# A change to a kernel

A Trainium2 kernel in raw Bass. Each change is traced through the code before it is run; then its result is given, and at the end why.

## The inputs

From the reference program:

~~~python
D_MODEL = 1024
BATCH = 1
SEQ = 512
DEPTH = 2
DEC_BATCH = 1
DEC_SEQ = 64
PAST_LEN = 1024
CHUNK = 64
N_MIXERS = 2
N_A = (DEPTH + 1) // 2
N_B = DEPTH // 2
SGU_CHUNK = 128
D_SGU = 2 * D_MODEL
SGU_GROUP_DIM = 128
SGU_GROUPS = D_SGU // SGU_GROUP_DIM
N_HEADS = 16
Q_LORA = 384
KV_LORA = 256
NOPE_DIM = 64
ROPE_DIM = 32
V_DIM = 64
QK_DIM = NOPE_DIM + ROPE_DIM
ATTN_SCALE = 1.0 / math.sqrt(QK_DIM)
ROPE_BASE = 10000.0
Q_BLOCK = 128
D_FF = 4 * D_MODEL
EPS = 1e-6
NEG_INF = -1e30
kernel_name = 'streaming_sgu_mla_hybrid_step'
_drawn_inputs = setup_inputs
def setup_inputs(seed: int = 0) -> dict:
    key = jax.random.key(seed)
    ks = jax.random.split(key, 24)
    def nrm(k, shape, scale):
        return jax.random.normal(k, shape, jnp.float32) * scale
    def gain(k, shape):
        return 1.0 + 0.1 * jax.random.normal(k, shape, jnp.float32)
    return {
        'x_prompt': nrm(ks[0], (BATCH, SEQ, D_MODEL), 1.0),
        'x_sample': nrm(ks[1], (DEC_BATCH, DEC_SEQ, D_MODEL), 1.0),
        'cache_kv_latent': nrm(ks[2], (N_B, DEC_BATCH, PAST_LEN, KV_LORA), 1.0),
        'cache_k_rope': nrm(ks[3], (N_B, DEC_BATCH, PAST_LEN, ROPE_DIM), 1.0),
        'mix_norm_g': gain(ks[4], (DEPTH, D_MODEL)),
        'mlp_norm_g': gain(ks[5], (DEPTH, D_MODEL)),
        'sgu_w_in': nrm(ks[6], (N_A, D_MODEL, 2 * D_SGU), D_MODEL ** -0.5),
        'sgu_norm_g': gain(ks[7], (N_A, D_SGU)),
        'sgu_w_s': nrm(ks[8], (N_A, SGU_GROUPS, SGU_CHUNK, SGU_CHUNK), 0.5 * SGU_CHUNK ** -0.5),
        'sgu_b_s': gain(ks[9], (N_A, SGU_GROUPS, SGU_CHUNK)),
        'sgu_w_out': nrm(ks[10], (N_A, D_SGU, D_MODEL), D_SGU ** -0.5),
        'mla_w_in': nrm(ks[11], (N_B, D_MODEL, Q_LORA + KV_LORA + ROPE_DIM), D_MODEL ** -0.5),
        'mla_q_norm_g': gain(ks[12], (N_B, Q_LORA)),
        'mla_kv_norm_g': gain(ks[13], (N_B, KV_LORA)),
        'mla_w_uq': nrm(ks[14], (N_B, Q_LORA, N_HEADS * QK_DIM), Q_LORA ** -0.5),
        'mla_w_ukv': nrm(ks[15], (N_B, KV_LORA, N_HEADS * (NOPE_DIM + V_DIM)), KV_LORA ** -0.5),
        'mla_q_nope_g': gain(ks[16], (N_B, NOPE_DIM)),
        'mla_q_rope_g': gain(ks[17], (N_B, ROPE_DIM)),
        'mla_k_nope_g': gain(ks[18], (N_B, NOPE_DIM)),
        'mla_k_rope_g': gain(ks[19], (N_B, ROPE_DIM)),
        'mla_w_o': nrm(ks[20], (N_B, N_HEADS * V_DIM, D_MODEL), (N_HEADS * V_DIM) ** -0.5),
        'mlp_w_up': nrm(ks[21], (DEPTH, D_MODEL, D_FF), D_MODEL ** -0.5),
        'mlp_w_down': nrm(ks[22], (DEPTH, D_FF, D_MODEL), D_FF ** -0.5),
    }
def setup_inputs(seed=0):
    import zlib
    import numpy as np
    out = dict(_drawn_inputs(seed))
    spreads = {}
    factors = {'cache_k_rope': 3.539,
     'mla_q_norm_g': 8.0,
     'mla_q_nope_g': 8.0,
     'mla_q_rope_g': 8.0,
     'mla_k_nope_g': 8.0}
    for name, (base, spread) in spreads.items():
        noise = np.random.default_rng([zlib.crc32(name.encode()), seed]).standard_normal(out[name].shape)
        drawn = base * np.exp(spread * noise) if base else spread * noise
        out[name] = jnp.asarray(drawn.astype(out[name].dtype))
    for name, factor in factors.items():
        out[name] = (out[name] * factor).astype(out[name].dtype)
    return out
~~~

## The kernel

This version passes the check below. Parts that the changes do not touch are left out, as marked.

~~~python
from contextlib import ExitStack
import numpy as np
import concourse.bass as bass
from concourse import mybir
F32 = mybir.dt.float32
F32R = mybir.dt.float32r
ALU = mybir.AluOpType
ACT = mybir.ActivationFunctionType
AX_X = mybir.AxisListType.X
P = 128
D = 1024
KD = D // P
SEQ, DEC, PAST = 512, 64, 1024
T = SEQ + DEC
TH = T // 2
NT = 5
# ... lines 17 to 21 left out
HEADS, NOPE, ROPE, VD = 16, 64, 32, 64
QK = NOPE + ROPE
QL, KL = 384, 256
KEYS = SEQ + PAST + DEC
# ... lines 26 to 30 left out
HG = 4
# ... lines 32 to 44 left out
PAIRS = 4
# ... lines 46 to 66 left out
PIECES, PV = [], []
# ... lines 68 to 75 left out
NP, NV = len(PIECES), len(PV)
# ... lines 77 to 141 left out
def build_trunk(nc, xt, gains, stream, ws, bs, sgu_gcol, sgu_grow, cache_ct, cache_krt, lat_g, q_nope_g,
                q_rope_g, k_nope_g, rope_cs, mask_rows, out_x, out_kv, out_kr, out_v):
    with ExitStack() as ctx:
# ... lines 145 to 160 left out
        kT = place("kT", [P, HG, KEYS], F32, a_at)
# ... lines 162 to 200 left out
        sq_sum = scratch("sq_sum", [P, T])
        act_t = scratch("act_t", [P, 2, T])
# ... lines 203 to 246 left out
        ps = ctx.enter_context(nc.psum_tensor("ps", [P, 8, 512], F32))
# ... lines 248 to 258 left out
        unit_done = sem_of("unit_done")
# ... lines 260 to 271 left out
        x_sq = sem_of("x_sq")
        first_sq = sem_of("first_sq")
        first_sq_added = sem_of("first_sq_added")
        sq_added = sem_of("sq_added")
# ... lines 276 to 307 left out
        lat_turned = sem_of("lat_turned")
        lat_hi = sem_of("lat_hi")
        lat_split = sem_of("lat_split")
        kr_turned = sem_of("kr_turned")
        kr_set = sem_of("kr_set")
# ... lines 313 to 388 left out
        def sample_at(pair, kt):
            if pair == 0:
                return kt * P
            return DEC + kt * P if kt < 8 else 0
# ... lines 393 to 399 stand in the diff
            if n == 0:
                return [(side[:, 0:DEC], SEQ, T)]
            if n == 1:
                return [(bank, 0, SEQ)]
            if n == 2:
                return [(side[:, 0:DEC], SEQ, T), (side[:, P:2 * P], 0, P)]
            return [(bank[:, P:SEQ], P, SEQ)]
        def latent_target(L):
            t = L % NT
# ... lines 409 to 411 left out
        def take_piece(eng, copy, p, g, piece_set):
            item, tiles = PIECES[p]
            w = len(tiles) * P
            eng.wait_ge(piece_turned, g * NP + (p + 1))
            if p >= DEEP:
                eng.wait_ge(pv_done, g * NV + (pv_of(p - DEEP) + 1))
            copy(turned[:, p % DEEP, 0:w], ps[:, PIECE_BANK + p % RING, 0:w]).then_inc(piece_set, 1)
# ... lines 419 to 424 left out
        def _(sp):
# ... lines 426 to 429 left out
            def plain(first, end, lows):
                for unit in range(first, end):
                    sp.wait_ge(split_lo, unit - first + lows + 1)
                    sp.dma_start(raw[:, unit % SLOTS, :], stream[unit]).then_inc(raw_loaded[unit % SLOTS], 16)
            def quarter(q, unit0, low0, dve_low0, last):
                for j in range(4, 12):
                    sp.wait_ge(split_lo, q * Q_LOW + (low0 - 4 + j - 3))
                    sp.dma_start(raw[:, j % SLOTS, :], stream[q * 16 + (unit0 + j)]).then_inc(raw_loaded[j % SLOTS], 16)
                for j in range(12, 16 if last else 20):
                    i = (j - 12) // 2
                    sp.wait_ge(split_lo, q * Q_LOW + (low0 + 4 + (i + 1) * len(POOL_LOW)))
                    sp.wait_ge(low_set, q * Q_DVE_LOW + (dve_low0 + (i + 1) * len(DVE_LOW)))
                    sp.dma_start(raw[:, j % SLOTS, :], stream[q * 16 + (unit0 + j)]).then_inc(raw_loaded[j % SLOTS], 16)
# ... lines 443 to 449 left out
        def _(pool):
# ... lines 451 to 462 left out
            def split(u, n, i, first=False, done_shift=0, high_shift=0):
                if not first:
# ... lines 465 to 467 left out
                    pool.wait_ge(unit_done, units)
                pool.wait_ge(raw_loaded[u], 16 if first else loads)
                nc.gpsimd.tensor_scalar(w_hi[:, u, :], raw[:, u, :], 1.0, 0.0, ALU.mult, ALU.add).then_inc(split_hi, 1)
# ... lines 471 to 475 left out
            nc.gpsimd.tensor_scalar(w_hi[:, 0, left], raw[:, 0, left], 1.0, 0.0, ALU.mult, ALU.add).then_inc(first_half, 1)
# ... lines 477 to 479 left out
            nc.gpsimd.tensor_scalar(w_hi[:, 0, right], raw[:, 0, right], 1.0, 0.0, ALU.mult, ALU.add).then_inc(split_hi, 1)
# ... lines 481 to 483 left out
            for u in range(1, SLOTS):
                split(u, u, 0, first=True)
            LATER = dict(done_shift=D_IN - U_IN, high_shift=-(U_IN - U_MLP0))
            with pool.Fori(1, U_MLP0 // SLOTS + 1, 1) as i:
                for u in range(SLOTS):
                    split(u, i * SLOTS + u, i)
            def low_unit(j, cast):
                u = j % SLOTS
# ... lines 492 to 510 stand in the diff
            def rope_products(tiles, rows):
                n = tiles.stop - tiles.start
                part = q_tok[0:rows, tiles, :, NOPE:QK]
                a, b = rope_a[0:rows, tiles], rope_b[0:rows, tiles]
                def table(which, lo, hi):
                    return cs_q[0:rows, which, tiles, lo:hi].unsqueeze(2).broadcast_to([rows, n, HG, hi - lo])
                h = ROPE // 2
                nc.gpsimd.tensor_tensor(a, part, table(0, 0, ROPE), ALU.mult).then_inc(q_step, 1)
                nc.gpsimd.tensor_tensor(b[:, :, :, 0:h], part[:, :, :, h:ROPE], table(1, 0, h),
# ... lines 520 to 522 left out
            with pool.Fori(0, NG, 1) as g:
# ... lines 524 to 531 left out
                for steps, tiles, rows in ((8, slice(0, 4), P), (11, slice(4, 5), DEC)):
                    rope_products(tiles, rows)
                    pool.wait_ge(q_step, g * 11 + steps)
                    nc.gpsimd.tensor_tensor(q_tok[0:rows, tiles, :, NOPE:QK], rope_a[0:rows, tiles],
                                            rope_b[0:rows, tiles], ALU.add).then_inc(q_ready, 1)
# ... lines 537 to 553 left out
        def _(pe):
# ... lines 555 to 559 left out
            def feature_tile(u, f, n, operand, ready, count, middle=None):
# ... lines 561 to 574 left out
                last.then_inc(unit_done, 1)
            H = (h_hi, h_lo)
            HID = (hid_hi, hid_lo)
            def norm_sums(s):
                if s == 0:
                    pe.wait_ge(first_sq_added, 2 * KD)
                else:
                    pe.wait_ge(sq_added, 9 * s + 1)
# ... lines 583 to 598 left out
            def token_chunk(chunk, parity, first_unit, width, between=None, h_count=None, tiles=None,
                            halves_apart=False, pack=False):
                for j in range(1 if h_count == 0 else 0, 4):
# ... lines 602 to 604 left out
                    for t in range(NT):
                        if j == 0:
# ... lines 607 to 610 left out
                            if tiles is not None and t in (0, 3):
                                pe.wait_ge(tile_read, tiles + (1 if t == 0 else 2))
# ... lines 613 to 643 left out
            last.then_inc(unit_done, 1)
            token_chunk(0, 0, 0, 512, h_count=0,
                        between={2: lambda: norm_sums(0)})
# ... lines 647 to 679 left out
            def product(i, p, op, bank, opens, ready):
                for k in range(PAIRS):
# ... lines 682 to 684 left out
                    out, first, last = ps[:, bank, 0:TH], opens and k == 0, k == PAIRS - 1
# ... lines 686 to 690 left out
                done.then_inc(unit_done, 1)
            def mlp(f0, l0, dve_l0, b0, h_count, s, spread_n):
# ... lines 693 to 729 left out
                with pe.Fori(1, 4, 1) as q:
# ... lines 731 to 735 left out
            def turn_latents(pieces):
                for L in pieces:
                    t = L % NT
# ... lines 739 to 754 stand in the diff
                for p in pieces:
                    pe.reg_mov(filled, g * pieces_by(p) + (p // 2 + 1))
                    pe.wait_ge(ident_set, 1)
                    pe.wait_ge(piece_set(p), filled)
                if waited:
                    pe.reg_mov(freed, g * NO + waited)
                    pe.wait_ge(ident_set, 1)
                    pe.wait_ge(out_read, freed)
                elif n == 0:
                    pe.reg_mov(freed, g * KT_N + KT_N)
                    pe.wait_ge(ident_set, 1)
                    pe.wait_ge(vals_set, freed)
                for m, kt in enumerate(PIECES[pieces[0]][1]):
                    for hh in range(2):
                        h = 2 * a + hh
                        to = slice(hh * VD, hh * VD + VD)
                        if kind == "prompt":
                            bank = SAMPLE_OUT if (a, blk) == (1, 0) else PROMPT_OUT
                            at = P if (a, blk) == (1, 0) else blk * P
                            last = nc.tensor.matmul(ps[to, bank, at:at + P], vals[:, kt, h * VD:(h + 1) * VD],
                                                    turned[:, pieces[hh] % DEEP, m * P:(m + 1) * P],
                                                    start=(kt == 0), stop=(kt == blk), skip_group_check=True)
                        else:
                            w = min(P, SKEYS - kt * P)
                            last = nc.tensor.matmul(ps[to, SAMPLE_OUT, 0:DEC], vals[0:w, 4 + kt, h * VD:(h + 1) * VD],
                                                    turned[0:w, pieces[0] % DEEP, m * P + hh * DEC:m * P + hh * DEC + DEC],
                                                    start=(kt == 0), stop=(kt == 8), skip_group_check=True)
                last.then_inc(pv_done, 1)
# ... lines 783 to 791 stand in the diff
                            pe.wait_ge(piece_odd, g * (NP - EVEN_PIECES))
                        last = three(ps[0:ROWS[t], q_bank(t), 0:HG * QK], cqT_hi[:, k, cols(t)], cqT_lo[:, k, cols(t)],
# ... lines 794 to 804 stand in the diff
                pe.wait_ge(split_lo, g * 4 + (L_GRP + 4))
                def turn_keys(j):
                    r = key_rows(j)
# ... lines 808 to 817 left out
                for j in range(KT_N):
# ... lines 819 to 822 left out
                    elif j == 3:
                        pe.wait_ge(q_read, g * NT + NT)
                    elif not first:
# ... lines 826 to 828 left out
                        last = three(ps[0:r, key_bank(j), :], cT_hi[:, k, keys], cT_lo[:, k, keys],
                                     w_hi[:, 3, w], w_lo[:, 3, w], k == 0, k == 1)
# ... lines 831 to 837 stand in the diff
                            out = ps[0:QK, 0, t * P:(t + 1) * P] if t < 4 else ps[0:QK, 1, 0:DEC]
                            last = nc.tensor.transpose(out, krr[0:rk, t, :], ident[0:rk, 0:rk])
                            if t >= 3:
# ... lines 841 to 847 stand in the diff
                            pe.reg_mov(freed, g * NT + (t - 1))
                        pe.wait_ge(ident_set, 1)
# ... lines 850 to 852 left out
                        for h in range(HG):
                            last = nc.tensor.transpose(ps[0:QK, t % 2, h * P:h * P + rq], q_tok[0:rq, t, h, :],
# ... lines 855 to 897 left out
                def turn(p):
                    item, tiles = PIECES[p]
# ... lines 900 to 943 left out
            def o_parts(ks, last=False):
# ... lines 945 to 949 left out
                if last:
                    done.then_inc(unit_done, 1)
# ... lines 952 to 964 left out
        def _(dve):
            def norm_stats(s):
                dve.wait_ge(stat_summed, s + 1)
                nc.vector.tensor_scalar(var_tok[:, 0:4], ps[:, STAT, 0:4], 1.0 / D, EPS, ALU.mult,
                                        ALU.add).then_inc(var_set, 1)
                nc.vector.tensor_scalar(var_tok[0:DEC, 4:5], ps[0:DEC, STAT, 4:5], 1.0 / D, EPS, ALU.mult,
                                        ALU.add).then_inc(var_set, 1)
# ... lines 972 to 980 left out
            def fold_samples(n, out, bank):
                width = out.shape[1]
                dve.wait_ge(fold_set, n + 1)
                nc.vector.tensor_tensor(out, ps[0:DEC, bank, 0:width], mixed[0:DEC, 0:width], ALU.add).then_inc(folded, 1)
            def clear_sums():
                nc.vector.memset(sq_sum[:], 0.0).then_inc(sq_added, 1)
            def low_part(m, s, nth=None):
                nth = m if nth is None else nth
                dve.wait_ge(h_hi_set, nth + (8 * s + 1))
                xm, hm, lm = x[:, ds(m, 1), :], h_hi[:, ds(m, 1), :], h_lo[:, ds(m, 1), :]
                nc.vector.scalar_tensor_tensor(out=lm, in0=xm, scalar=gains_sb[:, s, ds(m, 1)],
                                               in1=hm.bitcast(F32), op0=ALU.mult,
                                               op1=ALU.subtract).then_inc(h_ready, 1)
            def add_square(m, slot, s, nth=None):
                nth = m if nth is None else nth
                dve.wait_ge(x_sq, nth + (8 * s - 7))
                dve.wait_ge(sq_added, nth + (9 * s - 7))
# ... lines 998 to 1003 stand in the diff
            def next_operand(m, slot, s, nth=None):
                low_part(m, s, nth)
                add_square(m, slot, s, nth)
            def add_to_x(u, m, f, n):
                dve.wait_ge(unit_done, n + 1)
                dve.wait_ge(tile_read, f + 2)
                xm = x[:, ds(m, 1), :].rearrange("p o (n c) -> p (o n) c", n=2)
                nc.vector.tensor_tensor(xm, tile_psum(u % 2), xm, ALU.add).then_inc(tile_read, 1)
# ... lines 1012 to 1016 left out
            for n in range(2 * KD):
# ... lines 1018 to 1021 left out
                else:
                    dve.wait_ge(sq_added, 1)
                nc.vector.tensor_tensor(half, ps[:, 5 + n % 3, 0:TH], half, ALU.add).then_inc(first_sq_added, 1)
# ... lines 1025 to 1034 left out
            nc.vector.tensor_scalar(ss_v1[:], ss_v1[:], 1.0 / DS, EPS, ALU.mult, ALU.add).then_inc(rms_v_step, 1)
# ... lines 1036 to 1045 left out
            def gate(half):
                dve.wait_ge(half_loaded, half * 48 + 48)
                with dve.Fori(0, 2, 1) as i:
                    for u in range(4):
# ... lines 1050 to 1055 left out
                        dve.wait_ge(unit_done, f + (U_SGU + 1))
# ... lines 1057 to 1065 left out
                        nc.vector.scalar_tensor_tensor(
                            out=mixed[:, 0:SEQ].rearrange("p (c i) -> p c i", c=4),
                            in0=ps[:, b, :].rearrange("p (c i) -> p c i", c=4), scalar=sgu_g[:, ds(g, 1)],
                            in1=bias.broadcast_to([P, 4, P]), op0=ALU.mult, op1=ALU.add).then_inc(mix_read, 1)
                        nc.vector.scalar_tensor_tensor(
                            out=mixed[:, SEQ:T].unsqueeze(1), in0=ps[:, b + 1:b + 2, 0:DEC],
                            scalar=sgu_g[:, ds(g, 1)], in1=bias[:, :, 0:DEC], op0=ALU.mult,
                            op1=ALU.add).then_inc(mix_read, 1)
                        dve.wait_ge(u_set, g + 1)
                        dve.wait_ge(mix_read, g * 2 + 6)
                        nc.vector.tensor_tensor(mixed[:], mixed[:], act_t[:, slot, :], ALU.mult).then_inc(y_set, 1)
# ... lines 1077 to 1095 left out
            def mlp(f0, d0, unit0, l0, dve_l0, cast0, sum0, t0, b0, sq0, s, spread_n, last_s):
# ... lines 1097 to 1099 left out
                def add_weights(q, i, n):
# ... lines 1101 to 1105 left out
                    if n == 0:
                        dve.wait_ge(lifted, q * PAIRS + (sum0 // 4 + i + 1))
                        nc.vector.tensor_tensor(s1, s1, a22, ALU.add).then_inc(w_sum_set, 1)
# ... lines 1109 to 1122 left out
                def low_block(q, i, b):
                    dve.wait_ge(w_cast, q * Q_CAST + (cast0 + 4 + PRODUCTS * i + b + 1))
# ... lines 1125 to 1130 left out
                def up(q):
                    for j in range(8):
                        i, second = j // 2, j % 2
                        dve.wait_ge(unit_done, q * QUARTER + (d0 + j + 1))
# ... lines 1135 to 1166 left out
                def down(q, next_s=None):
                    for i in range(PAIRS):
# ... lines 1169 to 1171 left out
                        def add(p, m, cols, bank):
                            dve.wait_ge(unit_done, p0 + (p + 1))
                            dve.wait_ge(tile_read, e0 + p)
                            nc.vector.tensor_tensor(x[:, m, cols], ps[:, bank, 0:TH], x[:, m, cols],
                                                    ALU.add).then_inc(tile_read, 1)
# ... lines 1177 to 1179 left out
                        def end_sums(n):
                            if i + 1 < PAIRS:
                                add_weights(q, i + 1, n)
                        first, second = slice(0, TH), slice(TH, T)
                        if next_s is not None and i == 0:
                            clear_sums()
                        add(0, i + 4, second, Z)
                        if i == 0:
                            low_operand(q, PAIRS - 1, 2, slice(4, 7), slice(5, 8))
                        end_sums(2)
# ... lines 1190 to 1208 stand in the diff
                        dve.wait_ge(unit_done, p0 + 7)
                        dve.wait_ge(tile_read, e0 + 6)
                        nc.vector.tensor_tensor(halves(x[:, i + 4, :]),
                                                ps[:, X, 0:TH].unsqueeze(1).broadcast_to([P, 2, TH]),
                                                halves(x[:, i + 4, :]), ALU.add).then_inc(tile_read, 1)
                    if next_s is not None:
                        low_part(7, next_s, 7)
                        add_last_squares(next_s)
                with dve.Fori(0, 3, 1) as q:
# ... lines 1218 to 1224 left out
            nc.vector.memset(krr[:, :, 0:NOPE], 0.0).then_inc(krr_step, 1)
            nc.vector.scalar_tensor_tensor(out=gq_col[0:NOPE, :], in0=gq_col[0:NOPE, :], scalar=SCALE,
                                           in1=gk_col[0:NOPE, :], op0=ALU.mult, op1=ALU.mult).then_inc(gq_step, 1)
            nc.vector.memset(gq_col[NOPE:QK, :], SCALE).then_inc(gq_step, 1)
# ... lines 1229 to 1240 left out
            def norm_latents(which, steps, roots, sums_wanted):
                parts = [(0, QL), (QL, KL), (QL + KL, ROPE)]
                dve.wait_ge(ss_lat_set, sums_wanted)
                for w in which:
                    nc.vector.tensor_scalar(ss_lat[:, w, :], ss_lat[:, w, :], 1.0 / parts[w][1], EPS, ALU.mult,
                                            ALU.add).then_inc(lat_step, 1)
# ... lines 1247 to 1257 left out
                                                       op1=ALU.mult).then_inc(lat_ready, 1)
            def split_latents(pieces):
                for L in pieces:
# ... lines 1261 to 1269 stand in the diff
                dve.wait_ge(lat_ready, 3 * NT)
                for tiles, r in ((slice(0, 4), P), (slice(4, 5), DEC)):
                    k_in = lat[0:r, tiles, QL + KL:QL + KL + ROPE]
                    a, b = rope_a[0:r, tiles, 0, :], rope_b[0:r, tiles, 0, :]
                    nc.vector.tensor_tensor(a, k_in, cs_sb[0:r, 0, tiles, :], ALU.mult).then_inc(krr_step, 1)
                    nc.vector.tensor_tensor(b[:, :, 0:half], k_in[:, :, half:ROPE], cs_sb[0:r, 1, tiles, 0:half],
                                            ALU.mult).then_inc(krr_step, 1)
                    nc.vector.tensor_tensor(b[:, :, half:ROPE], k_in[:, :, 0:half], cs_sb[0:r, 1, tiles, half:ROPE],
                                            ALU.mult).then_inc(krr_step, 1)
                dve.wait_ge(krr_step, 7)
# ... lines 1280 to 1285 stand in the diff
            def low_out(n, g):
                kt = g * 2 + n // 2
                dve.wait_ge(out_hi, g * NO + (n + 1))
                for src, lo, hi in out_part(n):
                    last = nc.vector.tensor_tensor(hid_lo[:, ds(kt, 1), lo:hi], src.unsqueeze(1),
# ... lines 1291 to 1293 left out
            def head_group(g, first):
# ... lines 1295 to 1305 left out
                def query_step(n):
                    if n == 0:
                        dve.wait_ge(q_step_d, g * 9 + 5)
                        nc.vector.tensor_tensor(ss_q2[:], ss_q[:, :, :, 0], ss_q[:, :, :, 1],
                                                ALU.add).then_inc(q_step_d, 1)
                    elif n == 1:
                        dve.wait_ge(q_step_d, g * 9 + 6)
                        nc.vector.tensor_scalar(ss_q[:, :, :, 0:2], ss_q2[:].unsqueeze(3).broadcast_to([P, NT, HG, 2]),
                                                1.0 / NOPE, EPS, ALU.mult, ALU.add).then_inc(q_step_d, 1)
                        nc.vector.tensor_scalar(ss_q[:, :, :, 2], ss_q[:, :, :, 2], 1.0 / ROPE, EPS, ALU.mult,
                                                ALU.add).then_inc(q_step_d, 1)
# ... lines 1317 to 1322 left out
                def norm_keys(j):
# ... lines 1324 to 1327 left out
                    nc.vector.tensor_tensor(
                        k_norm[0:r, j % 3], ps[0:r, key_bank(j), 0:HG * NOPE].rearrange("p (h c) -> p h c", h=HG),
                        inv_k[0:r, j % 2].unsqueeze(2).broadcast_to([r, HG, NOPE]), ALU.mult).then_inc(k_ready, 1)
                def take_queries(t):
                    r = ROWS[t]
                    dve.wait_ge(q_turned, g * NT + (t + 1))
                    nc.vector.tensor_scalar(
                        qT[0:QK, :, cols(t)], ps[0:QK, t % 2, :].rearrange("p (h c) -> p h c", h=HG)[:, :, 0:r],
                        gq_col[0:QK, 0:1], None, ALU.mult).then_inc(qT_set, 1)
                for j in range(KT_N):
# ... lines 1338 to 1341 left out
                    nc.vector.reduce_sum(ss_k[0:r, j % 2], k_sq[0:r, j % 2].rearrange("p (h c) -> p h c", h=HG),
                                         AX_X).then_inc(k_summed, 1)
                    if j >= 1:
                        invert_key_roots(j - 1)
                        norm_keys(j - 1)
# ... lines 1347 to 1352 stand in the diff
                invert_key_roots(KT_N - 1)
                norm_keys(KT_N - 1)
# ... lines 1355 to 1393 left out
        def _(act):
# ... lines 1395 to 1401 left out
            def copy_low_half(bank, width):
                nc.scalar.copy(mixed[0:DEC, 0:width], ps[DEC:2 * DEC, bank, 0:width]).then_inc(fold_set, 1)
# ... lines 1404 to 1411 left out
            def square(m, slot, late=None):
                to = act_t[:, slot, :] if late is None else late_sq[:, late, :]
                nc.scalar.activation(to.unsqueeze(1), x[:, ds(m, 1), :], ACT.Square).then_inc(x_sq, 1)
# ... lines 1415 to 1420 left out
            def norm_take(n):
                act.wait_ge(rms_spread, n + 1)
                a, b = spread_banks(n)
                nc.scalar.copy(rms_bc[:, 0:SEQ], ps[:, a, :]).then_inc(rms_bc_set, 1)
                nc.scalar.copy(rms_bc[:, SEQ:T], ps[:, b, 0:DEC]).then_inc(rms_bc_set, 1)
# ... lines 1426 to 1442 left out
            nc.scalar.copy(h_pair[:, :, 0:DEC], h_hi[:, :, SEQ:T]).then_inc(pair_set, 1)
            act.wait_ge(h_ready, KD)
            nc.scalar.copy(h_pair[:, :, DEC:2 * DEC], h_lo[:, :, SEQ:T]).then_inc(pair_set, 1)
# ... lines 1446 to 1449 left out
            for c in range(4):
# ... lines 1451 to 1453 left out
                for t in (range(NT) if c == 3 else (3, 4, 0, 1, 2)):
# ... lines 1455 to 1457 left out
                    else:
                        act.wait_ge(unit_done, c * 4 + 4)
# ... lines 1460 to 1471 left out
            def gate(half):
                with act.Fori(0, 2, 1) as i:
                    for u in range(4):
# ... lines 1475 to 1477 left out
                        nc.scalar.activation(act_t[:, u % 2, :], act_t[:, u % 2, :], ACT.Gelu).then_inc(u_set, 1)
                        act.wait_ge(y_set, g + 1)
                        nc.scalar.copy(hid_hi[:, ds(m, 1), :], mixed[:].unsqueeze(1)).then_inc(hid_hi_set, 1)
# ... lines 1481 to 1493 left out
            def mlp(f0, d0, unit0, dve_l0, cast0, sum0, t0, b0, sq0, s, spread_n, last_s):
                norm_root(s)
                norm_take(spread_n)
                def cast_unit(q, j):
                    u = j % SLOTS
                    act.wait_ge(raw_loaded[u], q * 64 + loads_of(unit0 + j))
                    nc.scalar.copy(w_hi[:, u, :], raw[:, u, :]).then_inc(w_cast, 1)
                def cast_block(q, i, b):
# ... lines 1502 to 1506 left out
                    nc.scalar.copy(block_of(w_hi, b), factor(i, b)).then_inc(w_cast, 1)
                def lift(q, i):
# ... lines 1509 to 1512 left out
                    nc.scalar.copy(ps[:, S1_BANK, :], raw[:, slot, 0:512]).then_inc(lifted, 1)
                def cast_operand(i, ops, tmp):
                    nc.scalar.copy(op_hi[:, ops, i, :], hb[:, tmp, :]).then_inc(hid_hi_set, 1)
# ... lines 1516 to 1537 left out
                def down(q, next_s, to_come):
                    for i in range(PAIRS):
                        p0 = q * QUARTER + (d0 + 8 + PRODUCTS * i)
                        e0 = q * QUARTER + (f0 + 8 + PRODUCTS * i + 3)
                        for b in range(PRODUCTS):
                            if i + 1 < PAIRS:
                                act.wait_ge(unit_done, p0 + (b + 1))
                                cast_block(q, i + 1, b)
                                if b == 4 and i + 2 < PAIRS:
                                    lift(q, i + 2)
                            elif b in (1, 3, 5, 6) and to_come:
                                act.wait_ge(unit_done, p0 + (b + 1))
# ... lines 1550 to 1555 stand in the diff
                            act.wait_ge(stored, 16)
                            operand_and_square(i + 4, 1, next_s, i if i + 1 < PAIRS else None)
                        elif not to_come:
# ... lines 1559 to 1561 left out
                with act.Fori(0, 3, 1) as q:
# ... lines 1563 to 1570 left out
            for k in range(2):
                nc.scalar.copy(cT_hi[:, k, SEQ:SEQ + PAST], cache_raw[:, k, :]).then_inc(cache_hi, 1)
            norm_root(2)
            act.wait_ge(rms_set, 3)
            act.wait_ge(set_up, SETUPS)
            def take_latents(pieces):
                for L in pieces:
# ... lines 1578 to 1586 stand in the diff
                at, width = (0, QL) if c == 0 else (QL, KL + ROPE)
                for t in range(NT):
                    r = ROWS[t]
                    if t < NT - 1:
                        act.wait_ge(tok_done, 16 + 4 * c + t + 1)
                    else:
                        act.wait_ge(unit_done, D_IN + 4 * c + 4)
# ... lines 1594 to 1605 left out
            nc.scalar.activation(rms_lat[:, 1:3, :], ss_lat[:, 1:3, :], ACT.Sqrt).then_inc(rms_lat_set, 1)
            act.wait_ge(unit_done, D_GRP)
            act.dma_start(kT[NOPE:QK, :, SEQ:SEQ + PAST],
# ... lines 1609 to 1621 stand in the diff
                              lat[:, 0:4, QL:QL + KL]).then_inc(stored, 16)
                act.dma_start(out_kv[SEQ:T, :], lat[0:DEC, 4, QL:QL + KL]).then_inc(stored, 16)
                act.dma_start(out_kr[0:SEQ, :].rearrange("(t p) c -> p t c", p=P),
                              krr[:, 0:4, NOPE:QK]).then_inc(stored, 16)
                act.dma_start(out_kr[SEQ:T, :], krr[0:DEC, 4, NOPE:QK]).then_inc(stored, 16)
            def high_out(n, g):
                kt = g * 2 + n // 2
                act.wait_ge(stored, 16 * 5)
                act.wait_ge(pv_done, g * NV + ([PV.index(v) for v in PV if OUT_AFTER.get(v[:3], NO - 1) == n][-1] + 1))
# ... lines 1631 to 1633 left out
            def head_group(g, first):
# ... lines 1635 to 1638 left out
                for t in range(NT):
# ... lines 1640 to 1642 left out
                    else:
                        act.wait_ge(unit_done, g * 4 + (D_GRP + 3))
                    if t >= 2:
                        act.wait_ge(q_step_d, g * 9 + (t - 1))
                    nc.scalar.activation(q_sq[0:r, t % 2, :], ps[0:r, q_bank(t), 0:HG * QK], ACT.Square).then_inc(q_sq_set, 1)
                    nc.scalar.copy(q_tok[0:r, t].rearrange("p h c -> p (h c)"),
                                   ps[0:r, q_bank(t), 0:HG * QK]).then_inc(q_read, 1)
                def key_root(j):
                    act.wait_ge(k_summed, g * KT_N + (j + 1))
                    nc.scalar.activation(rms_k[:, j % 2], ss_k[:, j % 2], ACT.Sqrt, bias=eps_col[:, 0:1],
                                         scale=1.0 / NOPE).then_inc(rms_k_set, 1)
# ... lines 1654 to 1661 left out
                for j in range(KT_N):
# ... lines 1663 to 1666 left out
                    else:
                        act.wait_ge(unit_done, g * 4 + (D_GRP + 4))
                    if j >= 2:
                        act.wait_ge(k_summed, g * KT_N + (j - 1))
                    nc.scalar.activation(k_sq[0:r, j % 2, :], ps[0:r, b, 0:HG * NOPE], ACT.Square).then_inc(k_sq_set, 1)
                    if j >= 1:
                        key_root(j - 1)
                    nc.scalar.copy(vals[0:r, j, :], ps[0:r, b, HG * NOPE:512]).then_inc(vals_set, 1)
                    if j == 1:
                        act.wait_ge(q_step_d, g * 9 + 9)
                        nc.scalar.activation(rms_q[:], ss_q[:], ACT.Sqrt).then_inc(rms_q_set, 1)
# ... lines 1678 to 1684 stand in the diff
                    at = stat_of(i)
                    nc.scalar.activation(dst, src, ACT.Exp, bias=neg_max[:, at:at + 1],
                                         accum_out=sums[:, at:at + 1]).then_inc(probs_set, 1)
# ... lines 1688 to 1817 left out
~~~

## The check

Each version is built for the chip and then run in the instruction-level simulator with its race detector on. The run must end, and the outputs must be finite and agree with the reference within bounds. A version can fail by a data race, a semaphore race, a deadlock, NaN or inf, wrong values, a read of memory that it has not written, or a refusal by the build. The simulator fills memory that was never written with NaN and refuses most reads of bytes that still belong to an earlier tile. The race detector takes semaphore waits and drains, with what follows from them, as order. Queue order serves between TensorE's matmuls and transposes, except in the row-tile case below; on another engine it does not order a compute instruction's write after an earlier compute instruction's read, whatever the distance. It also counts as data races, when nothing orders them, two engines on one PSUM bank and 32-partition quadrant, reads included; two matmuls from different row tiles of one tiling mode into one bank and quadrant; and two Pool instructions in which different Q7 cores both read or both write the same 16 partitions, the cores being counted from each operand's start partition. A wait on an engine's compute instruction covers its earlier compute instructions. Most reads of SBUF or PSUM bytes last written under another tensor's name are refused, padding included.

## Change 1, to the kernel above

~~~diff
--- before.py
+++ after.py
@@ -393,7 +393,11 @@
         def q_bank(t):
             return (2, 3, 4, 0, 1)[t]
         def latent_bank(L):
-            return 2 + L % 3 if L < NT else 5 + (L - NT) % 3
+            return 2 + L % 3 if L < NT else 5 + (L - NT) // 2
+        def latent_col(L):
+            return 0 if L < NT else (L - NT) % 2 * 2 * P
+        def bank_mates(L):
+            return L + 1 if L < NT else min(2 * NT, L + 2 - (L - NT) % 2)
         def out_part(n):
             bank = ps[:, PROMPT_OUT, :]
             side = ps[:, SAMPLE_OUT, :]
@@ -492,19 +496,28 @@
                 pool.wait_ge(w_cast, cast)
                 nc.gpsimd.tensor_tensor(w_lo[:, u, :], raw[:, u, :], w_hi[:, u, :].bitcast(F32),
                                         ALU.subtract).then_inc(split_lo, 1)
-            def quarter(q, cast0, last):
+            def add_square(i, s):
+                pool.wait_ge(x_sq, 2 * i + (8 * s - 7))
+                pool.wait_ge(sq_added, i + (9 * s - 8))
+                nc.gpsimd.tensor_tensor(sq_sum[:], sq_sum[:], act_t[:, 0, :], ALU.add).then_inc(sq_added, 1)
+            def quarter(q, cast0, last, next_s=None):
                 for j in range(4):
                     low_unit(j, q * Q_CAST + (cast0 + j + 1))
                 for i in range(PAIRS):
+                    if next_s is not None and i >= 2:
+                        add_square(i - 2, next_s)
                     for b in POOL_LOW:
                         pool.wait_ge(w_cast, q * Q_CAST + (cast0 + 4 + PRODUCTS * i + b + 1))
                         nc.gpsimd.tensor_tensor(block_of(w_lo, b), factor(i, b), block_of(w_hi, b).bitcast(F32),
                                                 ALU.subtract).then_inc(split_lo, 1)
+                if next_s is not None:
+                    add_square(PAIRS - 2, next_s)
                 if not last:
                     for j in range(4):
                         low_unit(j, q * Q_CAST + (cast0 + 4 + PRODUCTS * PAIRS + j + 1))
-            with pool.Fori(0, 4, 1) as q:
+            with pool.Fori(0, 3, 1) as q:
                 quarter(q, 0, False)
+            quarter(3, 0, False, 2)
             with pool.Fori(U_IN // SLOTS + 1, U_GRP // SLOTS + 1, 1) as i:
                 for u in range(SLOTS):
                     split(u, i * SLOTS + u, i, **LATER)
@@ -739,16 +752,17 @@
                     r = ROWS[t]
                     n_k, at = (3, 0) if L < NT else (2, QL)
                     pe.wait_ge(lat_ready, L + 1)
-                    if L in (3, 4, 8, 9):
+                    if L in (3, 4):
                         pe.wait_ge(lat_split, L - 2)
+                    col = latent_col(L)
                     for k in range(n_k):
-                        last = nc.tensor.transpose(ps[:, latent_bank(L), k * P:k * P + r],
+                        last = nc.tensor.transpose(ps[:, latent_bank(L), col + k * P:col + k * P + r],
                                                    lat[0:r, t, at + k * P:at + (k + 1) * P], ident[0:r, 0:r])
                     last.then_inc(lat_turned, 1)
             token_chunk(4, 0, L_IN, QL, between={2: lambda: norm_sums(2)}, h_count=2 * KD, tiles=F_O, halves_apart=True)
             pe.wait_ge(var_set, 6)
             token_chunk(5, 1, L_IN + 4, KL + ROPE, halves_apart=True,
-                        between={1: lambda: turn_latents(range(0, 3)), 2: lambda: turn_latents(range(3, NT))})
+                        between={1: lambda: turn_latents(range(0, 2)), 2: lambda: turn_latents(range(2, NT))})
             def times_values(n, g):
                 kind, a, blk, pieces = PV[n]
                 waited = {("prompt", 1, 0): 1, ("prompt", 1, 1): 2}.get((kind, a, blk))
@@ -783,9 +797,11 @@
             def head_group(g, first):
                 if first:
                     pe.wait_ge(lat_split, NT)
-                for k in range(3):
+                everything = range(NT)
+                for k, tiles in ([(0, range(3)), (1, range(3)), (0, range(3, NT)), (1, range(3, NT)), (2, everything)] if first
+                                 else [(k, everything) for k in range(3)]):
                     pe.wait_ge(split_lo, g * 4 + (L_GRP + k + 1))
-                    for t in range(NT):
+                    for t in tiles:
                         if first and k == 0 and t == 3:
                             pe.wait_ge(tok_read, 10 + 30)
                         elif k == 0 and t == 1 and not first:
@@ -794,11 +810,12 @@
                                      w_hi[:, k, 0:HG * QK], w_lo[:, k, 0:HG * QK], k == 0, k == 2)
                         if k == 2 and t < NT - 1:
                             last.then_inc(q_done, 1)
-                    last.then_inc(unit_done, 1)
-                    if k == 1 and first:
-                        turn_latents(range(NT, 2 * NT))
-                    elif k == 0 and not first:
-                        times_values(NV - 1, g - 1)
+                    if NT - 1 in tiles:
+                        last.then_inc(unit_done, 1)
+                        if k == 1 and first:
+                            turn_latents(range(NT, 2 * NT))
+                        elif k == 0 and not first:
+                            times_values(NV - 1, g - 1)
                 if first:
                     pe.wait_ge(lat_split, 2 * NT)
                     pe.wait_ge(cache_split, 2)
@@ -831,7 +848,7 @@
                     last.then_inc(kv_done if j < KT_N - 1 else unit_done, 1)
                     if j >= 3:
                         turn_keys(j - 3)
-                    if first and j == 4:
+                    if first and j == 3:
                         pe.wait_ge(krr_step, 9)
                         for t in range(NT):
                             rk = ROWS[t]
@@ -841,7 +858,7 @@
                                 last.then_inc(kr_turned, 1)
                     for t in turns_behind(j):
                         if first and t == 0:
-                            pe.wait_ge(kr_set, 2)
+                            pe.wait_ge(kr_set, HG + 1)
                         rq = ROWS[t]
                         pe.reg_mov(filled, g * 2 + (1 if t < 4 else 2))
                         if t >= 2:
@@ -998,6 +1015,8 @@
                 nc.vector.tensor_tensor(sq_sum[:], sq_sum[:], act_t[:, slot, :], ALU.add).then_inc(sq_added, 1)
             def add_last_squares(s):
                 dve.wait_ge(x_sq, 8 * s)
+                dve.wait_ge(sq_added, 9 * s - 8 + PAIRS - 1)
+                nc.vector.tensor_tensor(sq_sum[:], sq_sum[:], act_t[:, 0, :], ALU.add).then_inc(sq_added, 1)
                 for n, sq in enumerate((late_sq[:, 0, :], late_sq[:, 1, :], late_sq[:, 2, :], act_t[:, 1, :])):
                     dve.wait_ge(sq_added, 9 * s - 7 + PAIRS + n)
                     nc.vector.tensor_tensor(sq_sum[:], sq_sum[:], sq, ALU.add).then_inc(sq_added, 1)
@@ -1190,19 +1209,16 @@
                         add(1, i, first, X)
                         if i + 1 < PAIRS:
                             low_block(q, i + 1, DVE_LOW[0])
-                        if next_s is not None and i:
-                            low_part(i + 3, next_s, 2 * i - 1)
                         add(2, i, first, Y)
                         end_sums(3)
                         add(3, i, second, Z)
                         add(4, i, second, X)
+                        if next_s is not None and i:
+                            low_part(i + 3, next_s, 2 * i - 1)
                         begin_sums(0)
                         add(5, i + 4, first, Y)
                         if next_s is not None:
                             low_part(i, next_s, 2 * i)
-                            dve.wait_ge(x_sq, 2 * i + (8 * next_s - 7))
-                            dve.wait_ge(sq_added, i + (9 * next_s - 7))
-                            nc.vector.tensor_tensor(sq_sum[:], sq_sum[:], act_t[:, 0, :], ALU.add).then_inc(sq_added, 1)
                         if i + 1 < PAIRS:
                             low_block(q, i + 1, DVE_LOW[1])
                         begin_sums(1)
@@ -1261,9 +1277,10 @@
                     r = ROWS[L % NT]
                     hi, lo, at = latent_target(L)
                     n_k = 3 if L < NT else 2
-                    dve.wait_ge(lat_hi, L + 1)
+                    col = latent_col(L)
+                    dve.wait_ge(lat_hi, bank_mates(L))
                     nc.vector.tensor_tensor(lo[:, :, at:at + r],
-                                            ps[:, latent_bank(L), 0:n_k * P].rearrange(
+                                            ps[:, latent_bank(L), col:col + n_k * P].rearrange(
                                                 "p (k c) -> p k c", k=n_k)[:, :, 0:r],
                                             hi[:, :, at:at + r].bitcast(F32), ALU.subtract).then_inc(lat_split, 1)
             def rotate_rope_key():
@@ -1280,6 +1297,13 @@
                 for tiles, r in ((slice(0, 4), P), (slice(4, 5), DEC)):
                     nc.vector.tensor_tensor(krr[0:r, tiles, NOPE:QK], rope_a[0:r, tiles, 0, :],
                                             rope_b[0:r, tiles, 0, :], ALU.add).then_inc(krr_step, 1)
+            def take_rope_key(h):
+                dve.wait_ge(kr_turned, 1)
+                nc.vector.tensor_copy(kT[NOPE:QK, h:h + 1, 0:SEQ], ps[NOPE:QK, 0:1, :]).then_inc(kr_set, 1)
+                if h == HG - 1:
+                    dve.wait_ge(kr_turned, 2)
+                    nc.vector.tensor_copy(kT[NOPE:QK, :, SEQ + PAST:KEYS],
+                                          ps[NOPE:QK, 1:2, 0:DEC].broadcast_to([ROPE, HG, DEC])).then_inc(kr_set, 1)
             norm_latents((0,), 0, 1, NT)
             split_latents(range(0, NT))
             norm_latents((1, 2), 2, 2, 3 * NT)
@@ -1347,6 +1371,8 @@
                     else:
                         for n in range(3):
                             query_step(n)
+                    if first and 4 <= j < 4 + HG:
+                        take_rope_key(j - 4)
                     for t in turns_behind(j):
                         if t < 4:
                             take_queries(t)
@@ -1550,6 +1576,7 @@
                                 cast_unit(q, 16 + b // 2)
                             if next_s is not None and b == 4:
                                 act.wait_ge(tile_read, e0 + 4)
+                                act.wait_ge(sq_added, i + (9 * next_s - 8))
                                 operand_and_square(i, 0, next_s)
                         if next_s is not None:
                             act.wait_ge(tile_read, e0 + 6)
@@ -1578,9 +1605,10 @@
                     r = ROWS[L % NT]
                     hi, lo, at = latent_target(L)
                     n_k = 3 if L < NT else 2
-                    act.wait_ge(lat_turned, L + 1)
+                    col = latent_col(L)
+                    act.wait_ge(lat_turned, bank_mates(L))
                     nc.scalar.copy(hi[:, :, at:at + r],
-                                   ps[:, latent_bank(L), 0:n_k * P].rearrange(
+                                   ps[:, latent_bank(L), col:col + n_k * P].rearrange(
                                        "p (k c) -> p k c", k=n_k)[:, :, 0:r]).then_inc(lat_hi, 1)
             parts = [(0, QL), (QL, KL), (QL + KL, ROPE)]
             for c in range(2):
@@ -1609,13 +1637,7 @@
                           cache_krt.unsqueeze(1).broadcast_to([ROPE, HG, PAST])).then_inc(rows_loaded, 16)
             act.dma_start(kT[QK:QK + 1, :, 0:SEQ], mask_rows[0:1]).then_inc(rows_loaded, 16)
             act.dma_start(qT[QK:QK + 1, :, 0:SEQ], mask_rows[1:2]).then_inc(rows_loaded, 16)
-            def take_rope_key():
-                act.wait_ge(kr_turned, 1)
-                nc.scalar.copy(kT[NOPE:QK, :, 0:SEQ],
-                               ps[NOPE:QK, 0:1, :].broadcast_to([ROPE, HG, SEQ])).then_inc(kr_set, 1)
-                act.wait_ge(kr_turned, 2)
-                nc.scalar.copy(kT[NOPE:QK, :, SEQ + PAST:KEYS],
-                               ps[NOPE:QK, 1:2, 0:DEC].broadcast_to([ROPE, HG, DEC])).then_inc(kr_set, 1)
+            def store_latents():
                 act.wait_ge(lat_ready, 3 * NT)
                 act.wait_ge(krr_step, 9)
                 act.dma_start(out_kv[0:SEQ, :].rearrange("(t p) c -> p t c", p=P),
@@ -1678,7 +1700,7 @@
                     if j >= 3:
                         take_keys(j - 3)
                     if first and j == 5:
-                        take_rope_key()
+                        store_latents()
                 key_root(KT_N - 1)
                 def exponentials(i, dst, src):
                     act.wait_ge(max_set, g * NI + (i + 1))
~~~

### Trace

**1. The hunks in order.**
- Helpers: `latent_bank` packs L=5..9 into banks 5, 6, 7. `latent_col` and `bank_mates` are new.
- Pool: `add_square` is new. The quarter loop becomes three trips plus `quarter(3, 0, False, 2)`. It touches `sq_sum`, `act_t[:, 0]`, `x_sq`, `sq_added`.
- PE `turn_latents`: columns added, waits for L=8, 9 dropped, the split between token slots altered.
- PE `head_group`: first-group query products reordered.
- PE: rope key transposes at j==3 instead of 4; the `kr_set` wait becomes HG+1.
- DVE `add_last_squares`: an extra wait and add.
- DVE `down`: `low_part` moved, in-loop square add removed.
- DVE `split_latents`, ACT `take_latents`: new columns and `bank_mates` waits.
- DVE `take_rope_key(h)` replaces the ACT copies; the ACT part becomes `store_latents`.
- ACT `down`: a new `sq_added` wait.

**2. Latent packing.** Banks for L=5..9 are 5, 5, 6, 6, 7 and columns 0, 256, 0, 256, 0. With n_k=2 the widest span is 256..512, which fits the 512-column bank. `bank_mates` gives 7, 7, 9, 9, 10. ACT copies L=5 only after `lat_turned` 7, so PE has left bank 5. DVE subtracts L=5 only after `lat_hi` 7, so ACT has left it as well. For L=9, ACT and DVE wait for 10. No bank is reused within the second set, so dropping the waits for 8 and 9 loses nothing there. L=3 and L=4 return to banks 2 and 3 and still wait `lat_split` 1 and 2. The transposes never accumulate, so two per bank do not disturb each other's data.

**3. Query order.** Does each bank still see k=0, 1, 2? Tiles 0..2 get k=0 then 1, tiles 3..4 likewise, then all get k=2. Each tile has its own bank (2, 3, 4, 0, 1), so start flags clear no other group. `if NT - 1 in tiles` fires at entries 3, 4 and 5: three `unit_done` increments as before, and the one for k=0 comes after its last use. The `tok_read` 40 wait sits in entry 3 before tile 3, hence before the latents are turned. This closes with the printed lines.

**4. The count on `sq_added`.** `clear_sums` increments it and so does every add from s=1 on. The first loop waits for 1, the clear for s=0. `norm_sums` waits `9 * s + 1`: 10 for s=1 and 19 for s=2. So s=1 leaves 10, the clear for s=2 makes 11, and eight adds make 19. The removed line waited `i + (9 * next_s - 7)`, which is 11 for i=0: the clear included. The kept wait `9*s - 7 + PAIRS + n` starts at 15, i.e. clear plus four adds. Both readings agree that the clear itself is 11.

The new lines all use `9 * s - 8`:
- Pool add i=0, 1, 2 waits 10, 11, 12. The values that stand for clear plus the preceding adds are 11, 12, 13.
- ACT before square i=0..3 waits 10, 11, 12, 13.
- DVE's fourth add waits 18-8+3 = 13. Clear plus three Pool adds is 14.

**5. Does another path order them?** For Pool i=0, yes with respect to the clear. ACT makes that square after `tile_read` e0+4, which covers DVE's clear before `add(0, ...)`, and Pool waits `x_sq` 9. So the first add is sound despite the value 10.

**6. ACT against Pool on `act_t[:, 0]`.** At i=1 ACT waits `tile_read` e0+4 and `sq_added` 11, then overwrites slot 0. The value 11 is reached by the clear alone. Pool's `add_square(0)`, which reads slot 0, raises it to 12. Pool issues it at its i=2, after the low blocks of i=1. The products behind `tile_read` at i=1 need those i=1 blocks, which precede the add, so they do not cover it. The i=2 blocks, which follow the add, are only needed at ACT's i=2. Formerly the add was DVE's, and a later `tile_read` covered it; moving it to Pool removed that cover. The body of `operand_and_square` is left out, so a wait there cannot be seen.

**7. DVE against Pool on `sq_sum`.** `add_last_squares` waits `x_sq` 16, all squares, and `sq_added` 13. The value 13 is reached by Pool's second add (11 clear, 12, 13). Pool's `add_square(PAIRS - 2)` still reads and writes `sq_sum` and brings 14. DVE's preceding instructions wait on products of i=3, which need Pool's i=3 blocks; the third add is issued after those. Nothing printed orders DVE's read and write of `sq_sum` against it. Both are read-modify-write, so one addend can also be lost. The later wait for 15 needs both increments and comes too late for this pair. By the printed lines nothing on ACT orders this pair either: `x_sq` covers ACT's squares and what ACT had waited for, and there ACT itself waits at most 13. The Trainium skill, in its architecture overview, states that engines run in parallel and synchronise only through semaphores.

**8. Pool's own adds.** Add 1 waits 11, already true after the clear, so its wait does not cover add 0's write of `sq_sum`. The Trainium skill's GPSIMD page warns about other cores' partitions; here every core stays on its own.

**9. Rope key on DVE.** Four copies plus the tail give `kr_set` 5 = HG+1, which matches. PE's transposes into banks 0 and 1 at j==3 follow the `q_read` wait for all five tiles at j==3. DVE copies partitions 64..95 to 64..95, PSUM to SBUF, fp32: legal. DVE reaches h=3 at j=7. If `turns_behind` yields t=0 before j=7, DVE would sit in `take_queries(0)` while PE waits for 5. That function is left out, so this stays open.

**10. `low_part` moved.** It still waits `h_hi_set` for its own block, and ACT's `operand_and_square(i, 0)` comes after `tile_read` e0+4, by now four adds on. For i≥1 the argument 2i-1 concerns the preceding pair's second operand, already produced by ACT after e0+6 of pair i-1. No wait cycle appears.

**11. Weighing.** The off-by-one in all three `sq_added` waits leaves steps 7 and 6 unordered as far as printed lines show. Both are data accesses, and step 6 comes first in program order. No wait value is plainly met by alternative increments, since 12 and 13 come only from Pool. A wait cycle from step 9 is possible but rests on an unseen function. The forecast is a data race on `act_t[:, 0]` or `sq_sum`.

Verdict before the run: it fails with a data race (chance of passing: 7 in 100).

### Result

The version failed with a data race.

~~~text
RaceCondition: Single-core race (core 0)
WRITE(act_t_79) without proper synchronization with prior op READ(act_t_79) which is Pool instruction #219, but this WRITE is only synchronized with Pool instructions through #218.
Prior Instruction I-841 :  PL TensorTensor wait:S[sq_added]>=10 out=[dt.float32@sq_sum_78_set:[[576, 128], [1, 576]]] in=[dt.float32@sq_sum_78_set:[[576, 128], [1, 576]], dt.float32@act_t_79_set:[[1152, 128], [1, 576]]] op=AluOpType.add  update:S[sq_added]++1
Current Instruction I-11368 : ACT Activation out=[dt.float32@act_t_79_set:[[1152, 128], [1, 576]]] in=[dt.float32@x_49_set+576:[[4608, 128], [1, 576]], 0, 1, 0] func=ActivationFunctionType.Square  update:S[x_sq]++1
~~~

## Trying a fix

Step 6, with the count of step 4: Pool #219, `wait:S[sq_added]>=10`, is add 0 reading `act_t[:, 0]`; ACT I-11368, input at `x` + 576, is square i=1, waiting only 11. All three `- 8` waits, steps 7 and 8 included, need one more.

~~~diff
--- before.py
+++ after.py
@@ -499,5 +499,5 @@
             def add_square(i, s):
                 pool.wait_ge(x_sq, 2 * i + (8 * s - 7))
-                pool.wait_ge(sq_added, i + (9 * s - 8))
+                pool.wait_ge(sq_added, i + (9 * s - 7))
                 nc.gpsimd.tensor_tensor(sq_sum[:], sq_sum[:], act_t[:, 0, :], ALU.add).then_inc(sq_added, 1)
             def quarter(q, cast0, last, next_s=None):
@@ -1016,5 +1016,5 @@
             def add_last_squares(s):
                 dve.wait_ge(x_sq, 8 * s)
-                dve.wait_ge(sq_added, 9 * s - 8 + PAIRS - 1)
+                dve.wait_ge(sq_added, 9 * s - 7 + PAIRS - 1)
                 nc.vector.tensor_tensor(sq_sum[:], sq_sum[:], act_t[:, 0, :], ALU.add).then_inc(sq_added, 1)
                 for n, sq in enumerate((late_sq[:, 0, :], late_sq[:, 1, :], late_sq[:, 2, :], act_t[:, 1, :])):
@@ -1577,5 +1577,5 @@
                             if next_s is not None and b == 4:
                                 act.wait_ge(tile_read, e0 + 4)
-                                act.wait_ge(sq_added, i + (9 * next_s - 8))
+                                act.wait_ge(sq_added, i + (9 * next_s - 7))
                                 operand_and_square(i, 0, next_s)
                         if next_s is not None:
~~~

Pool now waits 11, 12, 13, ACT 11 to 14 and DVE 14, so each wait includes the clear and every preceding add. No cycle appears: ACT's square i needs Pool's add i-1, which needs only the casts for pair i, made by ACT during pair i-1. The final count stays 19. The main risk is a second fault hidden behind this one, likely the rope key hand-over, whose `turns_behind` is left out. Chance of passing: 80 in 100.

The patched version passed the check.

The run confirms that the three raised waits together satisfy the check and that no deadlock follows; the patched version was not run on a chip. It cures the fault and keeps the adds on Pool. No run tested any of the three hunks alone. "All three `- 8` waits [...] need one more" is too strong. By the printed lines ACT's raised wait already covers the other two: Pool's add i waits for the `x_sq` of ACT's square i, which follows `sq_added` 11 + i, and DVE's `x_sq` 16 covers square i=3, which follows 14. The Pool and DVE hunks state the same order directly. "needs only the casts for pair i" is too narrow: Pool's add i-1 also waits for `x_sq` and `sq_added`, both met by earlier work.

## Why change 1 failed

The deciding rule is from the Trainium skill's architecture overview: engines run in parallel and synchronise only through semaphores. Before the change DVE did this add, and ACT's later `tile_read` wait on DVE covered the read of slot 0. With the add on Pool, none of the printed `tile_read` waits gives that order at i=1. `sq_added` gives it only from the value that the add itself brings, here 12. A chip could be harmed too: Pool could add the wrong square (not run).

The trace in hindsight. Step 6 decided it, on the count that step 4 supplied. The second fault, step 7, was not reported in the failing run; the patched version raises DVE's wait from 13 to 14, and the weak wait of step 8 between Pool's own adds is raised as well. The result settles step 6's doubt about the left-out body of `operand_and_square`: nothing there ordered the pair. Step 9 rested on the left-out `turns_behind`; the patched version keeps those lines and passes, so no deadlock follows from them in the simulator.

To carry over. When an add moves to another engine, recount its semaphore from the clear onward, and check that each refill of the buffer waits, directly or through another engine, for a value that cannot be reached before the moved reader is done. A wait on the old engine no longer covers the reader by itself.
